# A change to a kernel

A Trainium2 kernel in raw Bass. Each change is traced through the code before it is run; then its result is given, and at the end why.

## The inputs

From the reference program:

~~~python
D_MODEL = 1024
BATCH = 1
SEQ = 512
DEPTH = 2
N_META = 16
MLA_HEADS = 8
Q_LORA = 384
KV_LORA = 256
QK_NOPE = 64
QK_ROPE = 32
V_HEAD = 64
ROPE_THETA = 10000.0
Q_BLOCK = 128
HG_HEADS = 4
HG_KDIM = 128
HG_VDIM = 128
HG_CHUNK = 64
D_FF = 2816
EPS = 1e-6
NEG_BIG = -1e30
F_MIN = 1e-20
MLA_WIDTH = MLA_HEADS * V_HEAD
HG_FWIDTH = HG_HEADS * HG_KDIM
HG_WIDTH = HG_HEADS * HG_VDIM
IN_SPLITS = (Q_LORA, KV_LORA, QK_ROPE, HG_FWIDTH, HG_FWIDTH, HG_WIDTH, HG_WIDTH, D_MODEL, D_MODEL)
D_IN = sum(IN_SPLITS)
DEPTH_2 = 1
SSM_WIDTH = D_MODEL // 2
SSM_GROUP = 16
SSM_GROUPS = SSM_WIDTH // SSM_GROUP
SSM_STATE = 64
N_HEADS = 8
HEAD_DIM = 64
ATTN_WIDTH = N_HEADS * HEAD_DIM
KV_DIM = HEAD_DIM
IDX_HEADS = 4
IDX_DIM = 64
INDEX_TOPK = 256
N_BRANCH = 2
D_FF_2 = -(-8 * D_MODEL // (3 * 256)) * 256
RMS_EPS = 1e-6
DT_MIN = 1e-3
DT_MAX = 1e-1
IN_SIZES = (SSM_WIDTH, ATTN_WIDTH, KV_DIM, KV_DIM, IDX_HEADS * IDX_DIM, IDX_DIM, IDX_HEADS, N_BRANCH * D_MODEL)
def setup_inputs(seed=0):
    out = dict(first_inputs(seed))
    for name, value in second_inputs(seed + 1).items():
        if name != "x":
            out[name + "_2"] = value
    return out
def setup_inputs(seed=0):
    import zlib
    import numpy as np
    out = dict(_drawn_inputs(seed))
    spreads = {}
    factors = {'ffn1_norm': 3.308,
     'mix_norm': 3.058,
     'q_norm': 8.0,
     'kv_norm': 8.0,
     'hg_lb_raw': 2.827,
     'hg_norm': 4.759,
     'ffn2_norm': 3.972,
     'norm1_g_2': 4.723,
     'A_re_2': 64.0,
     'A_im_2': 36.392,
     'log_dt_2': 36.976,
     'B_re_2': 51.296,
     'B_im_2': 51.168,
     'C_re_2': 51.352,
     'C_im_2': 51.816,
     'b_glu_2': 44.317,
     'q_norm_g_2': 8.0,
     'k_norm_g_2': 8.0,
     'idx_k_norm_g_2': 7.672,
     'norm2_g_2': 3.569}
    for name, (base, spread) in spreads.items():
        noise = np.random.default_rng([zlib.crc32(name.encode()), seed]).standard_normal(out[name].shape)
        drawn = base * np.exp(spread * noise) if base else spread * noise
        out[name] = __import__('jax').numpy.asarray(drawn.astype(out[name].dtype))
    for name, factor in factors.items():
        out[name] = (out[name] * factor).astype(out[name].dtype)
    return out
~~~

## The kernel

This version passes the check below. Parts that the changes do not touch are left out, as marked.

~~~python
from contextlib import ExitStack
import numpy as np
import concourse.bass as bass
from concourse import mybir
F32 = mybir.dt.float32
F32R = mybir.dt.float32r
I32 = mybir.dt.int32
ALU = mybir.AluOpType
ACT = mybir.ActivationFunctionType
AX = mybir.AxisListType.X
P = 128
D = 1024
KD = D // P
N_META, SEQ = 16, 512
T1 = N_META + SEQ
DEPTH = 2
EPS = 1e-6
HEADS = 8
NOPE, ROPE, VHEAD = 64, 32, 64
QLORA, KVLORA = 384, 256
KQ, KKV = QLORA // P, KVLORA // P
QK = NOPE + ROPE
HG = 4
# ... lines 24 to 26 left out
GRP, STATE, PCH = 32, 64, 16
CH = 8
NCH = SEQ // CH
TOPK = 128
NEG = -1e30
TAKEN = -3e38
FFN_UNITS = 2 * FT + KD * len(SEGS)
U_F1 = 0
U_C = U_F1 + FFN_UNITS
U_UQ = U_C + KQ + KKV + 1
U_UKV = U_UQ + 6
U_HG = U_UKV + 8
U_GATE = U_HG + 16
# ... lines 40 to 57 left out
SPL, PAIRS = 4, 2
# ... lines 59 to 61 left out
C_ID, C_CAUSAL, C_ROT, C_SWAP, C_BD, C_ONES = (128 * i for i in range(6))
C_MASK = 768
C_COS = C_MASK + 8 * 128
C_SIN = C_COS + T1
C_CIDX = C_SIN + T1
C_KIDX = C_CIDX + NCH
C_PH = C_KIDX + CH + 1
C_EPS = C_PH + 6
NCONST = C_EPS + 4
V_GAIN = 0
V_LAYER = 72
V_D, V_BG, V_QG, V_KG, V_IG = 92, 96, 100, 101, 102
NVEC = 104
# ... lines 75 to 87 left out
def build(nc, a, out):
    with ExitStack() as ctx:
        place = [16512]
        def at(name, shape, dt=F32, offset=None):
            n = int(np.prod(shape[1:])) * 4
            o = place[0] if offset is None else offset
            if offset is None:
                place[0] += -(-n // 32) * 32
            return nc.alloc_sbuf_tensor_at(name, list(shape), dt, offset=o)
        hT = at("hT", [P, KD, T1])
        xh = at("xh", [P, KD, T1], F32R)
        xl_at = place[0]
        xl = at("xl", [P, KD, T1], F32R)
# ... lines 101 to 106 left out
        ah = at("ah", [P, KD, T1], F32R)
        al = at("al", [P, KD, T1], F32R)
        HK = at("HK", [P, HG, T1], F32, oa)
        HQ = at("HQ", [P, HG, T1], F32, oa + 4 * T1 * 4)
        HF = at("HF", [P, HG, T1], F32, oa + 8 * T1 * 4)
        HGT = at("HGT", [P, HG, T1], F32, oa + 12 * T1 * 4)
        S5P = at("S5P", [P, 16 * T1], F32, oa)
        tmp = at("tmp", [P, 6 * T1])
        rstd = at("rstd", [P, T1])
        con = at("con", [P, NCONST])
        vec = at("vec", [P, NVEC])
        s5v = at("s5v", [P, NS5])
        lpar = at("lpar", [P, DEPTH, 14])
        pcur = at("pcur", [P, 14])
        gcur = at("gcur", [P, 4 * KD])
        nmx = at("nmx", [P, 48])
        rsum = at("rsum", [P, 2, 8])
        rinv = at("rinv", [P, 2, 8])
        lbt = at("lbt", [P, 5, HG])
        top8 = at("top8", [P, 8])
# ... lines 127 to 134 stand in the diff
        ml = at("ml", [P, KD, T1], F32R, orr + KD * T1 * 4)
        def cc(o, n=128):
            return con[:, o:o + n]
        ident, causal, rotm, swap, bd64, ones = (cc(o) for o in (C_ID, C_CAUSAL, C_ROT, C_SWAP, C_BD, C_ONES))
        eps = con[:, C_EPS:C_EPS + 4]
        mask_i = con[:, C_MASK:C_MASK + 1024].bitcast(I32).rearrange("p (l t) -> p l t", l=8)
        pair = [ctx.enter_context(nc.psum_tensor(f"pair{i}", [P, 2, 512], F32)) for i in range(PAIRS)]
        aux45 = ctx.enter_context(nc.psum_tensor("aux45", [P, 2, 512], F32))
        aux67 = ctx.enter_context(nc.psum_tensor("aux67", [P, 2, 512], F32))
        bank = [aux45[:, 0, :], aux45[:, 1, :], aux67[:, 0, :], aux67[:, 1, :]]
# ... lines 145 to 147 left out
        S = {n: ctx.enter_context(nc.semaphore(n)) for n in ("apart s5v_in gate_sig gates_in split_hi split_done gemm_done evacuated norm_act x_ready ss_done rms_done rstd_ok "
# ... lines 149 to 160 left out
        def U(l, k, i=0):
            return (B2 + k if l is None else l * LAYER + k) + i * 4
        def apart(eng):
            eng.sem_inc(S["apart"], 1)
        def halves(ap, th):
            return ap.rearrange("p (a t) -> p a t", a=2)
        def psum_pair(k, th):
            return pair[k % PAIRS][:, :, 0:th]
# ... lines 169 to 174 stand in the diff
        qT = R[0:QK, 0:4224].rearrange("p (h t) -> p h t", h=HEADS)
        kT = R[0:QK, 4224:8448].rearrange("p (h t) -> p h t", h=HEADS)
# ... lines 177 to 179 left out
        rstd_q = R[:, 11008:11008 + T1]
        rstd_kv = R[:, 11008 + T1:11008 + 2 * T1]
        vT = tmp[:, 0:4 * T1].rearrange("p (j t) -> p j t", j=4)
        vtok2 = R[:, 0:2560].rearrange("p (c v) -> p c v", c=5)
        attnT = R[:, 2560:3072].rearrange("p (h t) -> p h t", h=HG)
# ... lines 185 to 191 stand in the diff
        uT = R[:, 0:2048].rearrange("p (j t) -> p j t", j=4)
        q2 = R[:, 2048:4096].rearrange("p (j t) -> p j t", j=4)
# ... lines 194 to 202 left out
        WW = [W, s5x[:, 0:1024].rearrange("p (g k c) -> p g k c", g=8, k=CH)]
        EE = [E, s5x[:, 1024:2176].rearrange("p (g k c) -> p g k c", g=8, k=CH + 1)]
        bts = [R[:, 11392:12544], s5x[:, 2176:3328]]
        WT = R[:, 9344:10368].rearrange("p (g r) -> p g r", g=8)
# ... lines 207 to 213 left out
        MG = S5P[:, 7424:7424 + 288].rearrange("p (g k) -> p g k", g=GRP)
        s5c = S5P[:, 7712:7712 + 16 * GRP].rearrange("p (n g) -> p n g", n=16)
# ... lines 216 to 224 stand in the diff
        ptbuf = [tmp[:, 2 * T1 + i * 640:2 * T1 + (i + 1) * 640].rearrange("p (c t) -> p c t", c=5) for i in range(2)]
        osb = tmp[:, 2336:2848]
# ... lines 227 to 245 left out
            return A.last[n] + sum(1 for i in range(len(A.tt)) if HEADS * i + HEADS + 1 < n)
        def mask1(i, c0, c1):
# ... lines 248 to 256 stand in the diff
            def load(l, k, src, kt, i=0):
                sp.wait_ge(S["gemm_done"], U(l, k, i) + 1)
                apart(sp)
                sp.dma_start(raw[:, k % SPL, 0:kt * P].rearrange("p (k m) -> p k m", k=kt), src).then_inc(raw_loaded[k % SPL], 16)
# ... lines 261 to 312 left out
            pool.sem_inc(S["evacuated"], PAIRS)
# ... lines 314 to 378 left out
        def _(pe):
            def gemm(l, k, kt, xs, th, i=0, ready=None, t0=0):
                pe.wait_ge(S["split_done"], U(l, k, i) + 1)
                pe.wait_ge(S["evacuated"], U(l, k, i) + 1)
                s = k % SPL
                pp = pair[k % PAIRS]
                for kk in range(kt):
                    if ready is not None:
                        pe.wait_ge(*ready(kk))
                    for n, (w, x) in enumerate(((wh, xs[0]), (wh, xs[1]), (wl, xs[0]))):
                        for h in range(2):
                            mm = nc.tensor.matmul(pp[:, h, 0:th], w[:, s, kk * P:(kk + 1) * P],
                                                  x[:, kk, t0 + h * th:t0 + (h + 1) * th],
                                                  start=(kk == 0 and n == 0), stop=(kk == kt - 1 and n == 2))
                mm.then_inc(S["gemm_done"], 1)
# ... lines 394 to 426 left out
            def attention(A, base, lhs_q, rhs_k, v_of, mask_of, between=None):
                tt, sm = A.tt, A.sem
                ctr = {"r": 0}
                def scores(n):
                    i, h = divmod(n, HEADS)
                    st, sz = tt[i]
                    K = st + sz
# ... lines 434 to 437 left out
                    if h == 0 and A is at2:
                        pe.wait_ge(S["negm_ok"], i + 1)
                    parts = [(bank[n % 2], 0, K)] if not wide else [(bank[0], 0, K // 2), (bank[1], K // 2, K)]
                    for b, c0, c1 in parts:
# ... lines 442 to 448 stand in the diff
                    if r:
# ... lines 450 to 452 left out
                def turn(n):
                    i, h = divmod(n, HEADS)
                    st, sz = tt[i]
                    pe.wait_ge(sm["p_done"], base * A.n + n + 1)
                    apart(pe)
                    for step, chunks in A.rounds:
# ... lines 459 to 461 left out
                        for x, c in enumerate(chunks):
                            ks, kn = tt[c]
                            mm = nc.tensor.transpose(bank[2][0:kn, x * 128:x * 128 + sz], pbuf[n % 2][0:sz, ks:ks + kn], ident[0:sz, 0:sz])
                        mm.then_inc(sm["pt_done"], 1)
                def values(n):
                    i, h = divmod(n, HEADS)
                    st, sz = tt[i]
# ... lines 469 to 473 left out
                    for x in range(i + 1):
                        ks, kn = tt[x]
                        mm = nc.tensor.matmul(bank[3][0:sz, h * 64:h * 64 + 64], ptbuf[n % 2][0:kn, x, 0:sz], v_of(x, kn, h),
                                              start=(x == 0), stop=(x == i))
                    mm.then_inc(sm["pv_done"], 1)
                def turn_out(i):
                    st, sz = tt[i]
# ... lines 481 to 498 left out
            def v_turns(src, count, nfeat, base):
                for i, (st, sz) in enumerate(tiles_of[count]):
                    r = base + i
                    if i >= 2:
                        pe.wait_ge(S["vt_copied"], r - 1)
                    for j in range(nfeat):
                        mm = nc.tensor.transpose(bank[2 + i % 2][0:sz, j * 128:(j + 1) * 128], src(j, st, sz), ident)
                    mm.then_inc(S["vt_done"], 1)
            pe.wait_ge(S["consts_in"], 16)
            norm_sum(KD, T1)
            with pe.Fori(0, DEPTH) as l:
# ... lines 510 to 512 left out
                for j in range(KQ + KKV):
                    gemm(l, U_C + j, KD, (xh, xl), th, ready=(lambda kk: (S["x_ready"], xb + kk + 1)) if j == 0 else None)
                    if j == KQ:
                        norm_sum(xb + KD + KQ, T1)
                gemm(l, U_C + 5, KD, (xh, xl), th)
# ... lines 518 to 533 stand in the diff
                v_turns(lambda j, st, sz: vT[:, j, st:st + sz], 0, 4, l * 10)
                def hg_inputs(n):
                    for q in hg_units(n):
                        gemm(l, U_HG + q, KD, (xh, xl), th)
                pe.wait_ge(S["vt_copied"], l * 10 + 5)
                attention(at1, l, lambda h, st, sz: qT[:, h, st:st + sz], lambda h, c0, c1: kT[:, h, c0:c1],
# ... lines 540 to 546 stand in the diff
                    for m in range(nl):
                        pe.wait_ge(S["kd_ready"], l * LEVELS + lv + 1)
                        if lv >= 2:
# ... lines 550 to 559 stand in the diff
                        lv += 1
                    pe.wait_ge(S["kq_ready"], l * 5 + i + 1)
# ... lines 562 to 564 left out
                    for h in range(HG):
                        mm = nc.tensor.transpose(bank[3][0:sz, h * 128:(h + 1) * 128], kh[:, h, 0:sz], ident)
                    mm.then_inc(S["kht_done"], 1)
                    pe.wait_ge(S["merged_lv"], l * LEVELS + lv)
                    for h in range(HG):
                        mm = nc.tensor.matmul(bank[2][:, h * 128:h * 128 + sz], vtok2[0:sz, i, h * 128:(h + 1) * 128],
                                              attnT[0:sz, h, 0:sz], start=True, stop=(i == 0))
                        if i > 0:
                            mm = nc.tensor.matmul(bank[2][:, h * 128:h * 128 + sz], Sst[:, h, :], qt[:, h, 0:sz],
                                                  start=False, stop=True)
                    mm.then_inc(S["o_done"], 1)
                    pe.wait_ge(S["kht_copied"], l * 5 + i + 1)
                    for h in range(HG):
                        mm = nc.tensor.matmul(bank[3][:, h * 128:(h + 1) * 128], khT[0:sz, h, :],
                                              vtok2[0:sz, i, h * 128:(h + 1) * 128], start=True, stop=True)
                    mm.then_inc(S["ds_done"], 1)
                for h in range(HG):
# ... lines 582 to 584 left out
                    for x in range(2):
                        mm = nc.tensor.matmul(aux45[:, x, 0:th], ones, tm(SQ)[:, x * th:(x + 1) * th], start=True, stop=True)
# ... lines 587 to 640 left out
            for b in range(4):
# ... lines 642 to 656 left out
                for g in range(8):
                    nc.tensor.matmul(bank[3][:, g * NCH:(g + 1) * NCH], TO[:, g, :], Uc[:, 8 * b + g, :], start=True, stop=False)
                    mm = nc.tensor.matmul(bank[3][:, g * NCH:(g + 1) * NCH], EE[b % 2][:, g, 1:CH + 1, :].rearrange("p k c -> p (k c)"),
# ... lines 660 to 672 left out
        def _(act):
            act.dma_start(vec[:, :], a["vectors"]).then_inc(S["params_in"], 16)
            for m in range(KD):
                act.dma_start(hT[:, m, :], a["h_in"][m * P:(m + 1) * P, :]).then_inc(h_in[m], 16)
            act.dma_start(con[:, :], a["shape_consts"]).then_inc(S["consts_in"], 16)
            act.dma_start(s5v[:, :], a["s5_vectors"]).then_inc(S["s5v_in"], 16)
            def hi(l, k, i, n):
                act.wait_ge(raw_loaded[k % SPL], landed(l, k, i))
                nc.scalar.activation(wh[:, k % SPL, 0:n], raw[:, k % SPL, 0:n], ACT.Copy).then_inc(S["split_hi"], 1)
            def ahead(l, k, i=0, turns=1):
                kts = KT2 if l is None else KT1 + KT1[:AHEAD]
                if k + AHEAD < len(kts):
                    first = 0 if turns > 1 else 4 * i if isinstance(i, int) else 0
# ... lines 686 to 693 stand in the diff
                nc.scalar.activation(halves(dst[:, 0:T], T), pa[:, :, 0:T // 2], ACT.Sqrt, scale=1.0 / (width * f * f),
                                     bias=eps[:, e:e + 1]).then_inc(S["rms_done"], 1)
# ... lines 696 to 699 left out
            def ffn(l, ub, fi, T, nrm, gain, last):
                k, f0 = ub, 0
                for g, nf in enumerate(SEGS):
                    def turn(i, turns, k=k, f0=f0):
                        for j in range(2):
                            n = fi * FT + f0 + j + i * 2
                            act.wait_ge(S["evacuated"], U(l, k + 2 * j, i) + 1 + PAIRS)
                            nc.scalar.activation(tm(SG, T), tm(GS, T), ACT.Silu).then_inc(S["silu_done"], 1)
# ... lines 708 to 751 left out
            def attention(A, base, between=None):
                tt, sm = A.tt, A.sem
                for n in range(A.n):
                    i, h = divmod(n, HEADS)
                    st, sz = tt[i]
                    K = st + sz
# ... lines 758 to 760 left out
                    if K > 512:
                        src, dst = aux45[0:sz, :, 0:K // 2], pbuf[n % 2][0:sz, 0:K].rearrange("p (a t) -> p a t", a=2)
                    else:
                        src, dst = bank[n % 2][0:sz, 0:K], pbuf[n % 2][0:sz, 0:K]
                    nc.scalar.activation(dst, src, ACT.Exp, bias=nmx[0:sz, n:n + 1],
                                         accum_out=rsum[0:sz, i % 2, h:h + 1]).then_inc(sm["p_done"], 1)
                    if between is not None:
                        between(n)
# ... lines 769 to 777 stand in the diff
            rms(0, T1, D, rstd)
            act.wait_ge(S["cur_ok"], 1)
            nc.scalar.activation(lbt[:, 1, :], lbt[:, 1, :], ACT.Exp)
            nc.scalar.activation(lbt[:, 2, :], lbt[:, 2, :], ACT.Exp).then_inc(S["act_step"], 1)
            with act.Fori(0, DEPTH) as l:
# ... lines 783 to 785 left out
                for j in range(KQ + KKV):
                    act.wait_ge(S["evacuated"], U(l, U_C + j) + 1 + PAIRS)
                    prep(ckr[:, j, :], pcur[:, j:j + 1], ah[:, j, :], T1)
                    ahead(l, U_C + j)
                rms(nb + 1, T1, QLORA, rstd_q, aux45, 1, QK ** -0.5)
                rms(nb + 2, T1, KVLORA, rstd_kv, aux67)
                for j in range(1 + 6 + 8):
                    ahead(l, U_C + 5 + j)
# ... lines 794 to 809 stand in the diff
                    while g < 2 * KD and 2 * g + 3 < lv:
                        gate(l, U_GATE, g, T1, l)
# ... lines 812 to 816 left out
                    nc.scalar.activation(HQ[:, :, st:st + sz], bank[2].rearrange("p (h t) -> p h t", h=HG)[:, :, 0:sz],
                                         ACT.Copy, scale=128 ** -0.5).then_inc(S["o_evac"], 1)
                gates_back(l, U_GATE, T1, gates1, l)
                for j in range(4):
                    nc.scalar.activation(ah[:, j, :], oT[:, j, :], ACT.Copy).then_inc(S["oth"], 1)
                act.wait_ge(S["o_evac"], l * 5 + 5)
                act.wait_ge(S["ds_done"], l * 5 + 5)
                for h in range(HG):
                    if h >= 1:
                        act.wait_ge(S["hgss"], l * HG + h)
                    nc.scalar.activation(tm(SQ), HQ[:, h, :], ACT.Square).then_inc(S["hgsq"], 1)
                    act.wait_ge(S["hgss"], l * HG + h + 1)
                    if h >= 1:
                        act.wait_ge(S["yb_in"], l * HG + h)
                    nc.scalar.activation(halves(tm(GS), T1), aux45[:, :, 0:T1 // 2], ACT.Sqrt, scale=1.0 / 128,
                                         bias=eps[:, 0:1]).then_inc(S["hgrms"], 1)
                    act.wait_ge(S["yb_in"], l * HG + h + 1)
                    nc.scalar.activation(ah[:, 4 + h, :], tm(A32), ACT.Copy).then_inc(S["ybhi"], 1)
# ... lines 835 to 837 left out
                residual(l, U_WO, nb + 3, lambda m: gcur[:, 2 * KD + m:2 * KD + m + 1], T1)
                ffn(l, U_F2, l * 2 + 1, T1, nb + 4, lambda m: gcur[:, 3 * KD + m:3 * KD + m + 1], residual)
# ... lines 840 to 848 stand in the diff
            act.wait_ge(S["evacuated"], U(None, U_IN2) + PAIRS)
# ... lines 850 to 853 left out
            for j in range(4):
                act.wait_ge(S["evacuated"], U(None, U_IN2 + j) + 1 + PAIRS)
# ... lines 856 to 860 left out
                act.dma_start(uscr[j * P:(j + 1) * P].rearrange("f j c -> f (j c)"), tm(SG, SEQ)).then_inc(S["u_out"], 16)
# ... lines 862 to 864 left out
            for j in range(6):
                src = q2[:, j, :] if j < 4 else (kk2 if j == 4 else ki2)
# ... lines 867 to 892 left out
            for n in range(12):
                if n % 2 == 0:
                    gates(4 + n // 2, 5 + n // 2)
                K = 128 * (n // 4 + 2)
# ... lines 897 to 940 left out
            for j in range(4):
# ... lines 942 to 944 left out
                nc.scalar.activation(ah[:, 4 + j, 0:SEQ], tm(A32, SEQ), ACT.Copy).then_inc(S["gl_act"], 1)
# ... lines 946 to 950 left out
            for j in range(4):
                nc.scalar.activation(ah[:, j, 0:SEQ], oT[:, j, 0:SEQ], ACT.Copy).then_inc(S["oth"], 1)
# ... lines 953 to 957 left out
        def _(dve):
            step = Seq(dve, S["dve_step"])
            v = nc.vector
# ... lines 961 to 972 stand in the diff
                v.reciprocal(dst[:, 0:T], dst[:, 0:T]).then_inc(S["rstd_ok"], 1)
                dve.wait_ge(S["rstd_ok"], n + 1)
            def add_residual(l, k, m, factor, T, i=0):
                dve.wait_ge(S["gemm_done"], U(l, k, i) + 1 + SPL)
                hm = hT[:, m, T1 - T:T1] if isinstance(m, int) else hT[:, bass.ds(m, 1), T1 - T:T1].rearrange("p o t -> p (o t)")
                v.scalar_tensor_tensor(halves(hm, T // 2), psum_pair(k, T // 2), factor, halves(hm, T // 2),
                                       ALU.mult, ALU.add).then_inc(S["evacuated"], 1)
# ... lines 980 to 1029 left out
            def attention(A, base, out_to, between=None):
# ... lines 1031 to 1033 left out
                def row_max(n):
                    i, h = divmod(n, HEADS)
                    st, sz = tt[i]
                    K = st + sz
# ... lines 1038 to 1059 left out
                def normalise(i):
                    st, sz = tt[i]
# ... lines 1062 to 1066 left out
                def copy_out(i):
                    st, sz = tt[i]
# ... lines 1069 to 1085 left out
            def v_copies(dst, count, nfeat, base):
                for i, (st, sz) in enumerate(tiles_of[count]):
                    dve.wait_ge(S["vt_done"], base + i + 1)
# ... lines 1089 to 1095 stand in the diff
            v.tensor_tensor(lbt[:, 1, :], r0, lbt[:, 0, :], ALU.subtract)
            v.tensor_tensor(lbt[:, 2, :], r1, lbt[:, 0, :], ALU.subtract).then_inc(S["cur_ok"], 1)
            dve.wait_ge(S["act_step"], 1)
            step(v.tensor_tensor(lbt[:, 3, :], lbt[:, 1, :], lbt[:, 2, :], ALU.add))
# ... lines 1100 to 1102 left out
            step(v.tensor_tensor(lbt[:, 2, :], lbt[:, 1, :], lbt[:, 2, :], ALU.add))
            v.tensor_tensor(lpar[:, 0, 5:9], lbt[:, 1, :], lbt[:, 1, :], ALU.subtract)
            step(v.tensor_tensor(lpar[:, 1, 5:9], lbt[:, 2, :], lbt[:, 1, :], ALU.subtract))
            for l in range(DEPTH):
# ... lines 1107 to 1112 stand in the diff
            with dve.Fori(0, DEPTH) as l:
                step.base, step.count = start_steps + l * STEPS, 0
# ... lines 1115 to 1122 left out
                for j in range(KQ + KKV):
                    evac(l, U_C + j, ckr[:, j, :], rstd[:, :], th)
                    prep(xb + KD + j, ckr[:, j, :], pcur[:, j:j + 1], ah[:, j, :], al[:, j, :], T1, j in (0, KQ))
# ... lines 1126 to 1135 stand in the diff
                evac(l, U_C + 5, tm(SG), rstd[:, :], th)
                inv_rms(nb + 2, T1, rstd_kv)
                for j in range(4):
                    dve.wait_ge(S["gemm_done"], U(l, U_UQ + j) + 1 + SPL)
                    v.tensor_tensor(halves(qT[0:64, 2 * j, :], th), psum_pair(U_UQ + j, th)[0:64], halves(rstd_q[0:64, :], th), ALU.mult)
# ... lines 1141 to 1170 stand in the diff
                    if lv >= 3 and lv % 2 == 1 and lv // 2 - 1 < 2 * KD:
                        gate(l, U_GATE, lv // 2 - 1, T1, l, rstd[:, :])
                lv = 0
                for i, (st, sz) in enumerate(TT1):
                    nl = sz.bit_length()
                    def blk(x, m, st=st, sz=sz):
                        return x[:, :, st:st + sz].rearrange("p h (b m) -> p h b m", m=m)
                    def merge(m, n, sz=sz):
                        dve.wait_ge(S["lv_done"], l * LEVELS + n + 1)
# ... lines 1180 to 1187 stand in the diff
                    dve.wait_ge(S["kd_ready"], l * LEVELS + lv + 1)
                    due(lv)
                    lv += 1
                    for m in range(1, nl):
                        hm = 1 << (m - 1)
                        fb = blk(HF, 2 * hm)
# ... lines 1194 to 1200 stand in the diff
                        due(lv)
                        nb_ = sz // (2 * hm)
                        step(v.tensor_tensor(sb[:, :, :, 0:hm], sb[:, :, :, 0:hm],
                                             fb[:, :, :, 2 * hm - 1:2 * hm].broadcast_to([P, HG, nb_, hm]), ALU.mult))
# ... lines 1205 to 1209 left out
                    v.tensor_tensor(qt[:, :, 0:sz], HQ[:, :, st:st + sz], HF[:, :, st:st + sz], ALU.mult).then_inc(S["kq_ready"], 1)
# ... lines 1211 to 1223 left out
                for h in range(HG):
# ... lines 1225 to 1227 left out
                    v.scalar_tensor_tensor(tm(A32), tm(US), pcur[:, 13:14], HGT[:, h, :], ALU.mult, ALU.mult).then_inc(S["yb_in"], 1)
                    dve.wait_ge(S["ybhi"], l * HG + h + 1)
                    v.tensor_tensor(al[:, 4 + h, :], tm(A32), ah[:, 4 + h, :].bitcast(F32), ALU.subtract).then_inc(S["yo_ready"], 1)
# ... lines 1231 to 1241 left out
            X2 = KD + DEPTH * TILES
            th = SEQ // 2
# ... lines 1244 to 1252 stand in the diff
            step(v.tensor_tensor(halves(rstd2[:, :], th), aux45[:, :, 0:th], halves(rstd1, th), ALU.mult))
            v.tensor_tensor(rstd2[:, :], rstd2[:, :], rstd1, ALU.mult).then_inc(S["f_var"], 1)
# ... lines 1255 to 1258 left out
            dsts = [uT[:, j, :] for j in range(4)] + [q2[:, j, :] for j in range(4)] + [kk2, vw, qi2[:, 0, :], qi2[:, 1, :], ki2]
            def norm2(j):
# ... lines 1261 to 1263 left out
                v.reciprocal(tm(US, SEQ), tm(GS, SEQ)).then_inc(S["n2_inv"], 1)
                dve.wait_ge(S["n2_inv"], j + 1)
                v.scalar_tensor_tensor(t, t, vec[:, g:g + 1], tm(US, SEQ), ALU.mult, ALU.mult).then_inc(S["n2_done"], 1)
# ... lines 1267 to 1330 left out
            def index_score(n):
                i, h = n // 4 + 1, n % 4
                K = 128 * (i + 1)
                dve.wait_ge(S["rel_done"], n + 1)
                w = vtk[:, i, 64 + h:65 + h]
                if h == 0:
                    v.tensor_scalar(negm[i], relb[n % 2][:, 0:K], w, None, ALU.mult).then_inc(S["rel_used"], 1)
                else:
                    v.scalar_tensor_tensor(negm[i], relb[n % 2][:, 0:K], w, negm[i], ALU.mult, ALU.add).then_inc(S["rel_used"], 1)
                dve.wait_ge(S["rel_used"], n + 1)
                if h == 3:
                    step(v.tensor_tensor(negm[i][:, K - 128:K], negm[i][:, K - 128:K], causal, ALU.add))
            def select():
                for i in range(1, 4):
                    for r in range(TOPK // 8):
# ... lines 1346 to 1352 stand in the diff
                    next(selection, None)
            for j in range(13):
                evac(None, U_IN2 + j, dsts[j], rstd2[:, :], th)
                if j < KD:
                    hm = hT[:, j, N_META:T1]
# ... lines 1358 to 1365 left out
            v_copies(vtk, 1, 1, DEPTH * 10)
# ... lines 1367 to 1373 stand in the diff
                index_score(n)
# ... lines 1375 to 1428 left out
                v.tensor_copy(halves(tm(GS, SEQ), th), psum_pair(U_GLU + j, th)).then_inc(S["evacuated"], 1)
# ... lines 1430 to 1461 left out
    for lv in range(8):
# ... lines 1463 to 1472 left out
    for n, (lo, hi) in enumerate(((h, 0.0), (np.pi, h), (h, np.pi), (np.pi, -h), (1.0, -1.0), (h, h))):
# ... lines 1474 to 1519 left out
~~~

## The check

Each version is built for the chip and then run in the instruction-level simulator with its race detector on. The run must end, and the outputs must be finite and agree with the reference within bounds. A version can fail by a data race, a semaphore race, a deadlock, NaN or inf, wrong values, a read of memory that it has not written, or a refusal by the build. The simulator fills memory that was never written with NaN and refuses most reads of bytes that still belong to an earlier tile. The race detector takes semaphore waits and drains, with what follows from them, as order. Queue order serves between TensorE's matmuls and transposes, except in the row-tile case below; on another engine it does not order a compute instruction's write after an earlier compute instruction's read, whatever the distance. It also counts as data races, when nothing orders them, two engines on one PSUM bank and 32-partition quadrant, reads included; two matmuls from different row tiles of one tiling mode into one bank and quadrant; and two Pool instructions in which different Q7 cores both read or both write the same 16 partitions, the cores being counted from each operand's start partition. A wait on an engine's compute instruction covers its earlier compute instructions. Most reads of SBUF or PSUM bytes last written under another tensor's name are refused, padding included.

## Change 1, to the kernel above

~~~diff
--- before.py
+++ after.py
@@ -127,8 +127,12 @@
         ybuf = at("ybuf", [P, SEQ])
         gst = at("gst", [P, 2, T1])
         rstd2 = at("rstd2", [P, SEQ])
+        identr = at("identr", [P, P], F32R)
+        causalr = at("causalr", [P, P], F32R)
         gnx = at("gnx", [P, DEPTH, KD])
+        ngo = place[0]
         negt = at("negt", [P, 1280])
+        negr = at("negr", [P, 1280], F32R, ngo)
         orr = place[0]
         R = at("R", [P, 13120])
         mh = at("mh", [P, KD, T1], F32R, orr)
@@ -169,6 +173,7 @@
         def tm(i, n=T1):
             return tmp[:, i * T1:i * T1 + n]
         GS, US, A32, SG, SQ, SQA = range(6)
+        SQ2 = (SQ, GS)
         MB = (A32, US)
         NORMS = 5
         TILES = KD + KQ + KKV + KD + KD
@@ -185,7 +190,7 @@
         Sst = R[:, 3072:3584].rearrange("p (h v) -> p h v", h=HG)
         kh = R[:, 3584:4096].rearrange("p (h t) -> p h t", h=HG)
         qt = R[:, 4096:4608].rearrange("p (h t) -> p h t", h=HG)
-        qd = [tmp[:, i * 512:i * 512 + 512].rearrange("p (h t) -> p h t", h=HG) for i in range(2)]
+        qd = [tmp[:, i * 256:i * 256 + 256].rearrange("p (h t) -> p h t", h=HG) for i in range(2)]
         kd = [tmp[:, 1024 + i * 512:1536 + i * 512].rearrange("p (h t) -> p h t", h=HG) for i in range(2)]
         suf = tmp[:, 2048:2560].rearrange("p (h t) -> p h t", h=HG)
         khT = tmp[:, 2560:3072].rearrange("p (h k) -> p h k", h=HG)
@@ -216,9 +221,12 @@
         yT = tmp[:, 0:2048].rearrange("p (j t) -> p j t", j=4)
         z_out = tmp[:, 2624:3136]
         relb = [ybuf, z_out]
+        negq = [negr[:, 64 * i * (i + 1):64 * (i + 1) * (i + 2)] for i in range(4)]
         negm = [negt[:, 64 * i * (i + 1):64 * (i + 1) * (i + 2)] for i in range(4)]
         gates1 = gat[:, :].rearrange("p (m t) -> p m t", t=T1)
         gates2 = gat[:, 0:2 * KD * SEQ].rearrange("p (m t) -> p m t", t=SEQ)
+        hgv = [gst[:, 0, :], gst[:, 1, :], negt[:, 0:T1], negt[:, T1:2 * T1]]
+        HG_SILU, HG_SIG, HG_F = 23, 33, 35
         def hg_units(n):
             return range(n * 16 // at1.n, (n + 1) * 16 // at1.n)
         pbuf = [tmp[:, i * T1:(i + 1) * T1] for i in range(2)]
@@ -248,9 +256,9 @@
             st, sz = TT1[i]
             if c1 <= st:
                 return 0, 0, None
-            return st - c0, st + sz - c0, causal[0:sz, 0:sz]
+            return st - c0, st + sz - c0, causalr[:, :] if sz == P else causal[0:sz, 0:sz]
         def mask2(i, c0, c1):
-            return 0, c1 - c0, negm[i]
+            return 0, c1 - c0, negq[i]
         block = ctx.enter_context(nc.Block())
         @block.sync
         def _(sp):
@@ -442,7 +450,7 @@
                         mm = nc.tensor.matmul(b[0:sz, 0:c1 - c0], lhs_q(h, st, sz), rhs_k(h, c0, c1), start=True, stop=mask_of(i, c0, c1)[2] is None)
                         m0, m1, msk = mask_of(i, c0, c1)
                         if msk is not None:
-                            mm = nc.tensor.matmul(b[0:sz, m0:m1], ident[0:sz, 0:sz], msk, start=False, stop=True)
+                            mm = nc.tensor.matmul(b[0:sz, m0:m1], identr[:, :] if sz == P else ident[0:sz, 0:sz], msk, start=False, stop=True)
                     mm.then_inc(sm["s_done"], 1)
                 def round_free():
                     r = ctr["r"]
@@ -518,16 +526,18 @@
                 norm_sum(xb + KD + KQ + KKV, T1, aux67)
                 for j in range(4):
                     gemm(l, U_UQ + j, KQ, (ah, al), th, ready=(lambda kk: (S["x_ready"], xb + KD + kk + 1)) if j == 0 else None)
-                def rotate(u, pa=aux45):
+                def rotate(u, pa=aux45, src=SG):
                     pe.wait_ge(S["evacuated"], U(l, u) + 1 + PAIRS)
                     for h in range(2):
-                        mm = nc.tensor.matmul(pa[:, h, 0:th], rotm, tm(SG)[:, h * th:(h + 1) * th], start=True, stop=True)
+                        mm = nc.tensor.matmul(pa[:, h, 0:th], rotm, tm(src)[:, h * th:(h + 1) * th], start=True, stop=True)
                     mm.then_inc(S["rot_done"], 1)
                 rotate(U_C + 5)
-                for j in range(2):
-                    gemm(l, U_UQ + 4 + j, KQ, (ah, al), th)
-                    rotate(U_UQ + 4 + j)
+                gemm(l, U_UQ + 4, KQ, (ah, al), th)
+                gemm(l, U_UQ + 5, KQ, (ah, al), th)
+                rotate(U_UQ + 4, aux45, GS)
                 for j in range(8):
+                    if j == 1:
+                        rotate(U_UQ + 5, aux67)
                     gemm(l, U_UKV + j, KKV, (ah[:, KQ:KQ + KKV, :], al[:, KQ:KQ + KKV, :]), th,
                          ready=(lambda kk: (S["x_ready"], xb + KD + KQ + kk + 1)) if j == 0 else None)
                 pe.wait_ge(S["evacuated"], U(l, U_HG) + PAIRS)
@@ -540,7 +550,7 @@
                           lambda x, kn, h: vtok[0:kn, x, h * 64:h * 64 + 64], mask1, hg_inputs)
                 pe.wait_ge(S["evacuated"], U(l, U_GATE) + PAIRS)
                 pe.wait_ge(at1.sem["pt_copied"], (l + 1) * (len(at1.rounds) + len(TT1)))
-                v_turns(lambda j, st, sz: HK[:, j, st:st + sz], 0, 4, l * 10 + 5)
+                v_turns(lambda j, st, sz: hgv[j][:, st:st + sz], 0, 4, l * 10 + 5)
                 lv = 0
                 for i, (st, sz) in enumerate(TT1):
                     nl = sz.bit_length()
@@ -550,10 +560,10 @@
                             pe.wait_ge(S["merged_lv"], l * LEVELS + lv - 1)
                         for h in range(HG):
                             if m == 0:
-                                lt, rt = HK[:, h, st:st + sz], HQ[:, h, st:st + sz]
+                                lt, rt, n = HK[:, h, st:st + sz], HQ[:, h, st:st + sz], sz
                             else:
-                                lt, rt = kd[m % 2][:, h, 0:sz], qd[m % 2][:, h, 0:sz]
-                            mm = nc.tensor.matmul(bank[lv % 2][0:sz, h * 128:h * 128 + sz], lt, rt, start=True, stop=True)
+                                lt, rt, n = kd[m % 2][:, h, 0:sz], qd[m % 2][:, h, 0:sz // 2], sz // 2
+                            mm = nc.tensor.matmul(bank[lv % 2][0:sz, h * 128:h * 128 + n], lt, rt, start=True, stop=True)
                         mm.then_inc(S["lv_done"], 1)
                         if lv % 2 == 1 and lv // 2 < 2 * KD:
                             gemm(l, U_GATE + lv // 2, KD, (xh, xl), th)
@@ -686,8 +696,8 @@
                     n = {kts[k + AHEAD + first + 4 * t] for t in range(turns)}
                     assert len(n) == 1
                     hi(l, k + AHEAD, i, P * n.pop())
-            def prep(src, gain, hi, T):
-                nc.scalar.activation(tm(SQ, T), src, ACT.Square)
+            def prep(src, gain, hi, T, sq=SQ):
+                nc.scalar.activation(tm(sq, T), src, ACT.Square)
                 nc.scalar.activation(hi, src, ACT.Copy, scale=gain).then_inc(S["norm_act"], 1)
             def rms(n, T, width, dst, pa=aux45, e=0, f=1.0):
                 act.wait_ge(S["ss_done"], n + 1)
@@ -769,9 +779,9 @@
             act.wait_ge(S["params_in"], 16)
             for m in range(KD):
                 act.wait_ge(h_in[m], 16)
-                if m >= 1:
-                    act.wait_ge(S["x_ready"], m)
-                prep(hT[:, m, :], vec[:, V_GAIN + m:V_GAIN + m + 1], xh[:, m, :], T1)
+                if m >= 2:
+                    act.wait_ge(S["x_ready"], m - 1)
+                prep(hT[:, m, :], vec[:, V_GAIN + m:V_GAIN + m + 1], xh[:, m, :], T1, SQ2[m % 2])
                 if m < AHEAD:
                     hi(0, m, 0, KD * P)
             act.wait_ge(S["consts_in"], 16)
@@ -794,16 +804,17 @@
                 def hg_inputs(n):
                     for q in hg_units(n):
                         ahead(l, U_HG + q)
+                    if n == HG_SILU:
+                        act.wait_ge(S["evacuated"], U(l, U_HG + 8) + PAIRS)
+                        for x in (HQ, HGT):
+                            for j in range(4):
+                                nc.scalar.activation(x[:, j, :], x[:, j, :], ACT.Silu).then_inc(S["hg_act"], 1)
+                    if n == HG_SIG:
+                        act.wait_ge(S["evacuated"], U(l, U_HG + 12) + PAIRS)
+                        for j in range(4):
+                            nc.scalar.activation(HK[:, j, :], HF[:, j, :], ACT.Sigmoid, scale=-1.0)
+                            nc.scalar.activation(HF[:, j, :], HF[:, j, :], ACT.Sigmoid).then_inc(S["hg_act"], 1)
                 attention(at1, l, hg_inputs)
-                act.wait_ge(S["evacuated"], U(l, U_GATE) + PAIRS)
-                for j in range(4):
-                    nc.scalar.activation(HQ[:, j, :], HQ[:, j, :], ACT.Silu).then_inc(S["hg_act"], 1)
-                for j in range(4):
-                    nc.scalar.activation(HGT[:, j, :], HGT[:, j, :], ACT.Silu).then_inc(S["hg_act"], 1)
-                act.wait_ge(S["vt_copied"], l * 10 + 10)
-                for j in range(4):
-                    nc.scalar.activation(HK[:, j, :], HF[:, j, :], ACT.Sigmoid, scale=-1.0)
-                    nc.scalar.activation(HF[:, j, :], HF[:, j, :], ACT.Sigmoid).then_inc(S["hg_act"], 1)
                 lv = g = 0
                 for i, (st, sz) in enumerate(TT1):
                     lv += sz.bit_length()
@@ -840,9 +851,9 @@
             n2 = 1 + DEPTH * NORMS
             X2 = KD + DEPTH * TILES
             for m in range(KD):
-                if m >= 1:
-                    act.wait_ge(S["x_ready"], X2 + m)
-                nc.scalar.activation(tm(SQ, SEQ), hT[:, m, N_META:T1], ACT.Square,
+                if m >= 2:
+                    act.wait_ge(S["x_ready"], X2 + m - 1)
+                nc.scalar.activation(tm(SQ2[m % 2], SEQ), hT[:, m, N_META:T1], ACT.Square,
                                      scale=vec[:, V_GAIN + 48 + m:V_GAIN + 49 + m]).then_inc(S["norm_act"], 1)
             act.wait_ge(S["f_var"], 1)
             nc.scalar.activation(rstd2[:, :], rstd2[:, :], ACT.Sqrt, scale=1.0 / D, bias=eps[:, 0:1]).then_inc(S["rms_done"], 1)
@@ -961,12 +972,12 @@
             def evac(l, k, dst, scale, th, i=0):
                 dve.wait_ge(S["gemm_done"], U(l, k, i) + 1 + SPL)
                 v.tensor_tensor(halves(dst, th), psum_pair(k, th), halves(scale, th), ALU.mult).then_inc(S["evacuated"], 1)
-            def prep(t, src, gain, hi, lo, T, first):
+            def prep(t, src, gain, hi, lo, T, first, sq=SQ):
                 dve.wait_ge(S["norm_act"], t + 1)
                 if first:
-                    v.tensor_copy(tm(SQA, T), tm(SQ, T))
+                    v.tensor_copy(tm(SQA, T), tm(sq, T))
                 else:
-                    v.tensor_tensor(tm(SQA, T), tm(SQA, T), tm(SQ, T), ALU.add)
+                    v.tensor_tensor(tm(SQA, T), tm(SQA, T), tm(sq, T), ALU.add)
                 return v.scalar_tensor_tensor(lo, src, gain, hi.bitcast(F32), ALU.mult, ALU.subtract).then_inc(S["x_ready"], 1)
             def inv_rms(n, T, dst):
                 dve.wait_ge(S["rms_done"], n + 1)
@@ -1089,7 +1100,7 @@
                     v.tensor_copy(dst[0:sz, i, 0:nfeat * 128], bank[2 + i % 2][0:sz, 0:nfeat * 128]).then_inc(S["vt_copied"], 1)
             dve.wait_ge(S["params_in"], 16)
             for m in range(KD):
-                prep(m, hT[:, m, :], vec[:, V_GAIN + m:V_GAIN + m + 1], xh[:, m, :], xl[:, m, :], T1, m == 0)
+                prep(m, hT[:, m, :], vec[:, V_GAIN + m:V_GAIN + m + 1], xh[:, m, :], xl[:, m, :], T1, m == 0, SQ2[m % 2])
             inv_rms(0, T1, rstd)
             r0, r1 = (vec[:, V_LAYER + 10 * l + 5:V_LAYER + 10 * l + 9] for l in range(2))
             step(v.tensor_tensor(lbt[:, 0, :], r0, r1, ALU.max))
@@ -1107,6 +1118,9 @@
                 v.tensor_scalar(lpar[:, l, 9:13], lpar[:, l, 5:9], -1.0, 1.0, ALU.mult, ALU.add)
                 v.tensor_copy(lpar[:, l, 0:5], vec[:, V_LAYER + 10 * l:V_LAYER + 10 * l + 5])
                 step(v.tensor_copy(lpar[:, l, 13:14], vec[:, V_LAYER + 10 * l + 9:V_LAYER + 10 * l + 10]))
+            dve.wait_ge(S["consts_in"], 16)
+            v.tensor_copy(identr[:, :], ident)
+            v.tensor_copy(causalr[:, :], causal)
             v.tensor_copy(gnx[:, 0, :], vec[:, V_GAIN + 24:V_GAIN + 24 + KD])
             step(v.tensor_tensor(gnx[:, 1, :], vec[:, V_GAIN + 48:V_GAIN + 48 + KD], vec[:, V_GAIN + 56:V_GAIN + 56 + KD], ALU.mult))
             start_steps = step.count
@@ -1126,10 +1140,10 @@
                     if j == KQ - 1:
                         dve.wait_ge(S["ss_done"], nb + 2)
                 inv_rms(nb + 1, T1, rstd_q)
-                def rope(n, dsts):
+                def rope(n, dsts, pa=aux45, src=SG):
                     dve.wait_ge(S["rot_done"], 3 * l + n + 1)
-                    v.tensor_tensor(tm(US), tm(SG), con[:, C_COS:C_COS + T1], ALU.mult)
-                    step(v.tensor_tensor(halves(tm(A32), th), aux45[:, :, 0:th], halves(con[:, C_SIN:C_SIN + T1], th), ALU.mult))
+                    v.tensor_tensor(tm(US), tm(src), con[:, C_COS:C_COS + T1], ALU.mult)
+                    step(v.tensor_tensor(halves(tm(A32), th), pa[:, :, 0:th], halves(con[:, C_SIN:C_SIN + T1], th), ALU.mult))
                     for x, dst in enumerate(dsts):
                         ins = v.tensor_tensor(dst, tm(US)[32 * (x % 4):32 * (x % 4) + 32, :], tm(A32)[32 * (x % 4):32 * (x % 4) + 32, :], ALU.add)
                     step(ins)
@@ -1141,30 +1155,33 @@
                     v.tensor_tensor(halves(qT[0:64, 2 * j + 1, :], th), psum_pair(U_UQ + j, th)[64:128], halves(rstd_q[64:128, :], th),
                                     ALU.mult).then_inc(S["evacuated"], 1)
                 rope(0, [kT[64:96, h, :] for h in range(HEADS)])
-                for j in range(2):
-                    evac(l, U_UQ + 4 + j, tm(SG), rstd_q, th)
-                    rope(1 + j, [qT[64:96, 4 * j + x, :] for x in range(4)])
+                evac(l, U_UQ + 4, tm(GS), rstd_q, th)
+                evac(l, U_UQ + 5, tm(SG), rstd_q, th)
+                rope(1, [qT[64:96, x, :] for x in range(4)], aux45, GS)
                 for j in range(4):
                     dve.wait_ge(S["gemm_done"], U(l, U_UKV + j) + 1 + SPL)
                     v.tensor_tensor(halves(kT[0:64, 2 * j, :], th), psum_pair(U_UKV + j, th)[0:64], halves(rstd_kv[0:64, :], th), ALU.mult)
                     v.tensor_tensor(halves(kT[0:64, 2 * j + 1, :], th), psum_pair(U_UKV + j, th)[64:128], halves(rstd_kv[64:128, :], th),
                                     ALU.mult).then_inc(S["evacuated"], 1)
+                    if j == 0:
+                        rope(2, [qT[64:96, 4 + x, :] for x in range(4)], aux67)
                 for j in range(4):
                     evac(l, U_UKV + 4 + j, vT[:, j, :], rstd_kv, th)
                 v_copies(vtok, 0, 4, l * 10)
                 dve.wait_ge(S["vt_copied"], l * 10 + 5)
-                hg_dst = [x[:, j, :] for x in (HQ, HGT, HF, HK) for j in range(4)]
+                hg_dst = [x[:, j, :] for x in (HQ, HGT, HF) for j in range(4)] + hgv
                 def hg_inputs(n):
                     for q in hg_units(n):
                         evac(l, U_HG + q, hg_dst[q], rstd[:, :], th)
+                    if HG_F <= n < HG_F + 4:
+                        j = n - HG_F
+                        dve.wait_ge(S["hg_act"], l * 12 + 8 + j + 1)
+                        step(v.tensor_scalar(HF[:, j, :], HF[:, j, :], pcur[:, 9 + j:10 + j], pcur[:, 5 + j:6 + j], ALU.mult, ALU.add))
+                        v.tensor_scalar(HF[:, j, :], HF[:, j, :], 1e-20, None, ALU.max)
+                        step(v.tensor_scalar(HK[:, j, :], HK[:, j, :], pcur[:, 9 + j:10 + j], None, ALU.mult))
                 attention(at1, l, oT, hg_inputs)
                 v_copies(vtok2, 0, 4, l * 10 + 5)
                 dve.wait_ge(S["vt_copied"], l * 10 + 10)
-                for j in range(4):
-                    dve.wait_ge(S["hg_act"], l * 12 + 8 + j + 1)
-                    step(v.tensor_scalar(HF[:, j, :], HF[:, j, :], pcur[:, 9 + j:10 + j], pcur[:, 5 + j:6 + j], ALU.mult, ALU.add))
-                    v.tensor_scalar(HF[:, j, :], HF[:, j, :], 1e-20, None, ALU.max)
-                    step(v.tensor_scalar(HK[:, j, :], HK[:, j, :], pcur[:, 9 + j:10 + j], None, ALU.mult))
                 v.memset(attnT[:, :, :], 0.0)
                 step(v.memset(tmp[:, 0:2048], 0.0))
                 def due(lv):
@@ -1180,8 +1197,17 @@
                         if n >= 1:
                             dve.wait_ge(S["merged_lv"], l * LEVELS + n)
                         apart(dve)
-                        v.copy_predicated(attnT[0:sz, :, 0:sz], mask_i[0:sz, m:m + 1, 0:sz].broadcast_to([sz, HG, sz]),
-                                          bank[n % 2][0:sz, :].rearrange("p (h t) -> p h t", h=HG)[:, :, 0:sz]).then_inc(S["merged_lv"], 1)
+                        dst = attnT[0:sz, :, 0:sz]
+                        msk = mask_i[0:sz, m:m + 1, 0:sz]
+                        src = bank[n % 2][0:sz, :].rearrange("p (h t) -> p h t", h=HG)
+                        if m == 0:
+                            v.copy_predicated(dst, msk.broadcast_to([sz, HG, sz]), src[:, :, 0:sz]).then_inc(S["merged_lv"], 1)
+                        else:
+                            hm = 1 << (m - 1)
+                            nb_ = sz // (2 * hm)
+                            v.copy_predicated(dst.rearrange("p h (b m) -> p h b m", m=2 * hm)[:, :, :, hm:],
+                                              msk.rearrange("p o (b m) -> p o b m", m=2 * hm)[:, :, :, hm:].broadcast_to([sz, HG, nb_, hm]),
+                                              src[:, :, 0:sz // 2].rearrange("p h (b m) -> p h b m", m=hm)).then_inc(S["merged_lv"], 1)
                     if i >= 1:
                         dve.wait_ge(S["o_done"], l * 5 + i)
                     v.memset(suf[:, :, 0:sz], 1.0).then_inc(S["kd_ready"], 1)
@@ -1194,7 +1220,7 @@
                         sb = blk(suf, 2 * hm, 0)
                         if m >= 3:
                             dve.wait_ge(S["lv_done"], l * LEVELS + lv - 1)
-                        v.tensor_tensor(blk(qd[m % 2], 2 * hm, 0)[:, :, :, hm:], blk(HQ, 2 * hm)[:, :, :, hm:], fb[:, :, :, hm:], ALU.mult)
+                        v.tensor_tensor(qd[m % 2][:, :, 0:sz // 2].rearrange("p h (b m) -> p h b m", m=hm), blk(HQ, 2 * hm)[:, :, :, hm:], fb[:, :, :, hm:], ALU.mult)
                         v.tensor_tensor(blk(kd[m % 2], 2 * hm, 0)[:, :, :, 0:hm], blk(HK, 2 * hm)[:, :, :, 0:hm], sb[:, :, :, 0:hm],
                                         ALU.mult).then_inc(S["kd_ready"], 1)
                         dve.wait_ge(S["kd_ready"], l * LEVELS + lv + 1)
@@ -1244,9 +1270,9 @@
             for m in range(KD):
                 dve.wait_ge(S["norm_act"], X2 + m + 1)
                 if m == 0:
-                    v.tensor_copy(tm(SQA, SEQ), tm(SQ, SEQ)).then_inc(S["x_ready"], 1)
+                    v.tensor_copy(tm(SQA, SEQ), tm(SQ2[0], SEQ)).then_inc(S["x_ready"], 1)
                 else:
-                    v.tensor_tensor(tm(SQA, SEQ), tm(SQA, SEQ), tm(SQ, SEQ), ALU.add).then_inc(S["x_ready"], 1)
+                    v.tensor_tensor(tm(SQA, SEQ), tm(SQA, SEQ), tm(SQ2[m % 2], SEQ), ALU.add).then_inc(S["x_ready"], 1)
                 dve.wait_ge(S["x_ready"], X2 + m + 1)
             rstd1 = rstd[:, N_META:T1]
             dve.wait_ge(S["ss_done"], n2 + 1)
@@ -1346,7 +1372,7 @@
                         step(v.max(top8[:, :], negm[i]))
                         step(v.match_replace(negm[i], top8[:, :], negm[i], TAKEN))
                         yield
-                    v.tensor_scalar(negm[i], negm[i], TAKEN * 0.5, NEG, ALU.is_gt, ALU.mult).then_inc(S["negm_ok"], 1)
+                    v.tensor_scalar(negq[i], negm[i], TAKEN * 0.5, NEG, ALU.is_gt, ALU.mult).then_inc(S["negm_ok"], 1)
             pieces, selection = discretise(), select()
             def pick(n):
                 for _ in range(n):
@@ -1367,7 +1393,7 @@
             dve.wait_ge(S["vt_copied"], DEPTH * 10 + 4)
             gates(2, 4)
             next(pieces)
-            v.tensor_copy(negm[0], causal).then_inc(S["negm_ok"], 1)
+            v.tensor_copy(negq[0], causal).then_inc(S["negm_ok"], 1)
             for n in range(12):
                 if n % 2 == 0:
                     gates(4 + n // 2, 5 + n // 2)
~~~

### Trace

1. The hunks in order.
- Allocations: `identr`, `causalr` (F32R, 512 bytes per partition each) and `negr`, over the bytes of `negt`.
- `SQ2 = (SQ, GS)`.
- `qd` shrinks to 256 columns per buffer.
- `negq` views `negr`. `hgv` puts four HG value rows in `gst` and `negt`. `HG_SILU, HG_SIG, HG_F = 23, 33, 35`.
- `mask1`, `mask2` and the mask matmul use F32R operands.
- Rotations gain `pa` and `src` (aux45/aux67, SG/GS).
- `v_turns` reads `hgv`; level matmuls for m > 0 have `sz // 2` columns.
- ACT `prep`, the first norm and the last norm alternate SQ and GS, with the `x_ready` wait one trip looser. Silu and Sigmoid move into attention.
- DVE `prep` takes `sq`; copies fill `identr` and `causalr`; rope is reordered; the HF/HK arithmetic moves; `merge` and `qd` are compact; the final square sum takes SQ2; selection writes `negq`.

2. Names on shared bytes. Can PE read `negq` bytes last written as `negt`? `negm[i]` starts at 0, 128, 384, 768 and ends at 128, 384, 768, 1280. `v.tensor_scalar(negq[i], negm[i], ...)` reads region i as `negt` and rewrites it all as `negr`; `negq[0]` comes from `tensor_copy`. `negm_ok` orders the PE reads, and select does not return to region i. Closed.

3. `hgv[2:4]` uses 2*528 = 1056 of 1280 columns, written and read as `negt`, or as `gst` for rows 0 and 1. Printed gate calls start after `v_copies(vtok2...)` and its wait. The body of `gate` is left out.

4. Mask matmul. Both operands are F32R for sz = 128 and both F32 otherwise. For the 16-row tile the F32 pair remains. DVE waits `consts_in` before the copies, and a step after them covers them. Mask value -1e30 times 1.0 survives reduced precision. In `mask2` the moving width is at most 512, one bank.

5. Rotations. GS takes UQ+4, then SG takes UQ+5. SG was last read by `rope(0)`, which ends with steps. `rotate(U_UQ + 4, aux45, GS)` waits for an evacuation issued after rope 0's aux45 read. `rotate(U_UQ + 5, aux67)` waits for one issued after `inv_rms(nb + 2)`, hence after ACT read aux67. PE rotates before UKV+1, DVE ropes after evacuating UKV+0: no cycle. `rot_done` stays three per layer. `vT` overlies GS..SG, but its evacuations follow rope 2.

6. Moved activations. Assuming 40 turns, units 0..7 are evacuated by turn 19 and unit 11 by turn 29. ACT waits for `U_HG + 8` at 23 and for `U_HG + 12` at 33. DVE asks for `hg_act` 12l+9..12l+12 in turns 35..38; eight Silu and four Sigmoid increments supply 12. ACT needs at turn 33 only earlier DVE work, so no cycle shows. HK bytes lie over `ah`, last read by UKV gemms before the HG evacuations. The dropped `vt_copied` wait protected HK as the value source, which it no longer is.

7. Compact levels. At sz = 128, m = 1: hm = 1, 64 blocks, 64 columns; at m = 7: hm = 64, one block, 64 columns. At sz = 16, m = 4: hm = 8, 8 columns. `qd` is written in (b m) order, and `merge` reads `src[:, :, 0:sz // 2]` in the same order into the second half of each 2*hm block. Shapes are [sz, 4, nb, hm] throughout. The two `qd` buffers (0..511) stay clear of `kd` at 1024. The merged pairs are the right halves against left-half keys, provided the mask is what the level name says; its construction is left out.

8. First norm, SQ and GS buffers. ACT at m = 2 waits `x_ready` 1, so DVE has finished prep 0, the last reader of SQ. At m = 7 it waits for 6, so prep 5, the last reader of GS, is done. The squares themselves are safe.

9. First norm, accumulator `SQA`, held in one buffer. Does anything order prep m after prep m-1 on DVE? Before: ACT waited `x_ready` m before raising `norm_act` to m+1, and DVE waited `norm_act` m+1. That round trip proved prep m-1 complete. After, the chain is:
- m = 0: `v.tensor_copy(tm(SQA, T), tm(sq, T))`, then the `lo` instruction raising `x_ready` to 1.
- m = 1: DVE waits `norm_act` 2. ACT raises that with no `x_ready` wait, since `if m >= 2`. Then `v.tensor_tensor(tm(SQA, T), tm(SQA, T), tm(sq, T), ALU.add)` reads and rewrites SQA.
- m = 4: `norm_act` 5 follows `x_ready` 3, which proves prep 2 complete, not prep 3.
- m = 7: `norm_act` 8 follows `x_ready` 6, which proves prep 5 complete, not prep 6.

So no semaphore orders consecutive SQA updates. `prep` is printed whole and the loop calls it directly; no step or wait sits inside.

10. Does queue order help? One `scalar_tensor_tensor` stands between. The Trainium skill's VectorE page says the pipeline flush does not make a same-engine read-after-write safe. It also says one intervening DVE op removed the measured staleness, so silicon might give right numbers. The check takes waits and drains as order, and queue order on DVE does not put a write after an earlier read at any distance: prep 2's SQA write follows prep 1's SQA read with nothing proving prep 1 done. A counterweight: ACT's `HK` Sigmoid reads HF and the next instruction rewrites HF, an unwaited pair also in the passing kernel, so some such pairs may escape the detector.

11. The other preps. For the ckr norm, ACT waits for the evacuation of unit j, issued on DVE after prep j-1, so SQA is ordered. In the final norm DVE keeps `dve.wait_ge(S["x_ready"], X2 + m + 1)` each trip, which closes the hazard there. The first norm has no such line.

12. Weighing. Ropes, banks, counts, aliases and compact levels close on printed lines; gate internals, space and mask construction stay unseen. The open place is SQA in the first norm, met at the very start and on every schedule: the looser ACT wait removed the only proof that DVE's previous update finished. The forecast is a data race on SQA between DVE instructions, with some doubt because one instruction separates them.

Verdict before the run: it fails with a data race (chance of passing: 36 in 100).

### Result

The version failed with a data race.

~~~text
RaceCondition: Single-core race (core 0)
READ(tmp_63) without proper synchronization with prior op WRITE(tmp_63) which is DVE instruction #1, but this READ is only synchronized with DVE instructions through #0.
Prior Instruction I-17007 : DVE TensorCopy wait:S[norm_act]>=1 out=[dt.float32@tmp_63_set+2640:[[3168, 128], [1, 528]]] in=[dt.float32@tmp_63_set+2112:[[3168, 128], [1, 528]]] 
Current Instruction I-17010 : DVE TensorTensor wait:S[norm_act]>=2 out=[dt.float32@tmp_63_set+2640:[[3168, 128], [1, 528]]] in=[dt.float32@tmp_63_set+2640:[[3168, 128], [1, 528]], dt.float32@tmp_63_set:[[3168, 128], [1, 528]]] op=AluOpType.add 
~~~

## Why change 1 failed

Another version passed the same check. Against the failing version:

~~~diff
--- before.py
+++ after.py
@@ -1100,6 +1100,8 @@
                     v.tensor_copy(dst[0:sz, i, 0:nfeat * 128], bank[2 + i % 2][0:sz, 0:nfeat * 128]).then_inc(S["vt_copied"], 1)
             dve.wait_ge(S["params_in"], 16)
             for m in range(KD):
+                if m >= 1:
+                    dve.wait_ge(S["x_ready"], m)
                 prep(m, hT[:, m, :], vec[:, V_GAIN + m:V_GAIN + m + 1], xh[:, m, :], xl[:, m, :], T1, m == 0, SQ2[m % 2])
             inv_rms(0, T1, rstd)
             r0, r1 = (vec[:, V_LAYER + 10 * l + 5:V_LAYER + 10 * l + 9] for l in range(2))
~~~

In the first norm, `prep` for m = 0 runs `v.tensor_copy(tm(SQA, T), tm(sq, T))`. For m = 1 it reads the same bytes in `v.tensor_tensor(tm(SQA, T), tm(SQA, T), tm(sq, T), ALU.add)`. These are I-17007 and I-17010, both at tmp +2640 = 5*528, the SQA row.

The only wait between the copy and the add is `norm_act` >= 2. ACT used to raise it after waiting `x_ready` 1, which showed that DVE's prep 0 had finished. The change made that `if m >= 2:` with `S["x_ready"], m - 1`. So `norm_act` 2 says nothing about prep 0, and later trips prove only prep m-2.

The deciding rule is the check's: waits and drains order, and DVE queue order does not order this read after the write. The message confirms it.

The repair's `dve.wait_ge(S["x_ready"], m)` under `if m >= 1:` waits for prep m-1's last instruction, which covers its SQA write. It is a true completion wait and a cure. Until the change, the ACT round trip protected these DVE lines.

Chip harm is not settled (not run). The VectorE skill page says the pipeline flush does not make a same-engine read-after-write safe, but one intervening DVE op removed the measured staleness. Here one `scalar_tensor_tensor` stands between.

The trace in hindsight. The forecast was right. Step 9 decided it: `norm_act` 2 carries no `x_ready` wait, and trips 4 and 7 prove only preps 2 and 5.

Step 9 is false in "no step or wait sits inside": `prep` opens with `dve.wait_ge(S["norm_act"], t + 1)`, which the same step had used. In the first norm that wait just does not prove the previous trip's SQA update complete.

Step 1 is false in "Rotations gain `pa` and `src`" as to `rotate`, which already had `pa=aux45`; `rope` gains both.

Step 10 took its example for the detector from a write after a read, while the message names a read after a write. The result settles the doubt of step 12, whether one intervening instruction would satisfy the detector: it does not.

Step 6's "HK bytes lie over `ah`" rests on the left-out definition of `oa`.

To carry over. When a cross-engine wait is loosened to double-buffer one operand, check every single-buffered accumulator in the same loop: the old round trip may have been the only proof that the engine's own previous update had finished.
